# A change to a kernel

A Trainium2 kernel in Tile. Each change is traced through the code before it is run; then its result is given, and at the end why.

## The inputs

From the reference program:

~~~python
D_MODEL = 1024
BATCH = 1
SEQ = 1024
DEPTH = 1
HEAD_DIM = 64
N_HEADS_A = 8
N_KV_A = 2
GQA_GROUP = N_HEADS_A // N_KV_A
N_HEADS_B = 8
WIDTH_A = N_HEADS_A * HEAD_DIM
WIDTH_B = N_HEADS_B * HEAD_DIM
KV_WIDTH_A = N_KV_A * HEAD_DIM
IN_WIDTH = WIDTH_A + 2 * KV_WIDTH_A + 3 * WIDTH_B
D_FF = 2816
CONV_WIDTH = 3
GRID_W = 64
ROPE_THETA = 10000.0
ROPE_AXIS_DIM = HEAD_DIM // 2
Q_BLOCK = 128
DIL_BLOCK = 64
DILATED_PATTERNS = ((128, 1), (512, 4), (2048, 16))
NORM_EPS = 1e-6
NEG_INF = -1e30
kernel_name = "hybrid_gqa_axialrope_dilated_alibi_convffn"
_drawn_inputs = setup_inputs
def setup_inputs(seed: int = 0) -> dict:
    key = jax.random.key(seed)
    ks = jax.random.split(key, 16)
    f32 = jnp.float32
    def gain(k, n):
        return 1.0 + 0.05 * jax.random.normal(k, (n,), f32)
    return {
        "x": jax.random.normal(ks[0], (BATCH, SEQ, D_MODEL), f32),
        "norm1_g": gain(ks[1], D_MODEL),
        "w_in": jax.random.normal(ks[2], (D_MODEL, IN_WIDTH), f32) * D_MODEL ** -0.5,
        "qa_norm_g": gain(ks[3], HEAD_DIM),
        "ka_norm_g": gain(ks[4], HEAD_DIM),
        "qb_norm_g": gain(ks[5], HEAD_DIM),
        "kb_norm_g": gain(ks[6], HEAD_DIM),
        "outa_norm_g": gain(ks[7], WIDTH_A),
        "outb_norm_g": gain(ks[8], WIDTH_B),
        "w_out": jax.random.normal(ks[9], (WIDTH_A + WIDTH_B, D_MODEL), f32) * (WIDTH_A + WIDTH_B) ** -0.5,
        "norm2_g": gain(ks[10], D_MODEL),
        "w_up": jax.random.normal(ks[11], (D_MODEL, 2 * D_FF), f32) * D_MODEL ** -0.5,
        "conv_w": jax.random.normal(ks[12], (CONV_WIDTH, 2 * D_FF), f32) * CONV_WIDTH ** -0.5,
        "conv_b": 0.02 * jax.random.normal(ks[13], (2 * D_FF,), f32),
        "w_down": jax.random.normal(ks[14], (D_FF, D_MODEL), f32) * D_FF ** -0.5,
    }
def setup_inputs(seed=0):
    import zlib
    import numpy as np
    out = dict(_drawn_inputs(seed))
    spreads = {}
    factors = {'conv_b': 4.717}
    for name, (base, spread) in spreads.items():
        noise = np.random.default_rng([zlib.crc32(name.encode()), seed]).standard_normal(out[name].shape)
        drawn = base * np.exp(spread * noise) if base else spread * noise
        out[name] = __import__('jax').numpy.asarray(drawn.astype(out[name].dtype))
    for name, factor in factors.items():
        out[name] = (out[name] * factor).astype(out[name].dtype)
    return out
~~~

## The kernel

This version passes the check below.

~~~python
from contextlib import ExitStack
import numpy as np
import concourse.bass as bass
import concourse.bacc as _bacc
import concourse.tile as _tile
from concourse import mybir
from concourse._compat import with_exitstack
from concourse.bass_utils import run_bass_kernel_spmd as _run
F32 = mybir.dt.float32
F32R = mybir.dt.float32r
BF = mybir.dt.bfloat16
AF = mybir.ActivationFunctionType
OP = mybir.AluOpType
AX = mybir.AxisListType
S = 1024
D = 1024
HD = 64
FF = 2816
NBLK = FF // 128
NPAIR = NBLK
EPS = 1e-6
NEG = -1e30
PATTERNS = ((128, 1), (512, 4), (2048, 16))
O_IDF = 0
O_GA = 128
O_GB = 384
O_CW = 512
O_SM = 688
O_QAB = 832
O_F = O_QAB + 8192
NF = O_F + 9232
R_XT = 0
R_K2A = 16384
R_KHA = R_K2A + 2048
R_VA = R_KHA + 2048
R_W = R_VA + 4096
R_KNA = R_W + 9216
R_IDR = R_W + 10240
NR = R_IDR + 128
SM_SS1 = O_SM
SM_E1 = O_SM + 8
SM_R1 = O_SM + 16
SM_MC = O_SM
SM_G1 = O_SM + 24
SM_T = O_SM + 32
F_RAW = [O_F + 7168, O_F + 7680, O_F + 8192, O_F, O_F + 512]
F_RAW0 = O_F + 3072
F_JNK = O_F + 1024
F_ROPE = O_F + 1536
F_TAB = O_F + 2560
F_SQ = O_F + 3072
F_QN = O_F + 4096
F_T1 = O_F + 5120
F_T2 = O_F + 5632
F_STG = O_F + 6144
F_KR = O_F + 8704
R_QD = R_XT
R_QLN = R_XT + 1024
R_Q2A = R_XT + 2048
R_QLA = R_XT + 3072
R_PH = R_XT + 4096
R_PL = R_XT + 6144
R_VB = R_XT + 8192
R_QLB = (R_XT + 1024, R_XT + 10240)
R_KN = R_XT + 12288
R_SET = (R_W, R_K2A)
R_TAB = (R_XT + 13312, R_XT + 14464)
F_P = O_F
F_OS = O_F + 1536
F_TMX = (O_F + 2560, O_F + 3904)
F_KN = (O_F + 5248, O_F + 5760)
F_VBN = O_F + 6272
F_VCN = O_F + 6784
F_JK2 = (O_F + 7312, O_F + 7568)
F_OSB = O_F + 7824
F_CNT = O_F + 8848
R_WO = [R_W + 8192, R_K2A + 6144, R_W, R_W + 2048, R_W + 4096, R_K2A, R_K2A + 2048, R_K2A + 4096]
F_X = O_F
F_OG = O_F + 2560
F_G2 = O_F + 3584
F_HN = O_F + 4608
F_JK3 = O_F + 7312
F_WOR = [O_F + 5632, O_F + 7824, O_F + 4608]
R_T2 = R_W
R_T3 = R_K2A
R_T4 = R_W + 4096
R_OP = [R_W + 8192, R_W + 9216, R_K2A + 6144, R_K2A + 7168, R_K2A + 4096, R_K2A + 5120]
F_UR = [O_F + 5632, O_F + 6656, O_F + 7680, O_F + 2560]
F_S = [O_QAB + 3072, O_QAB + 3584, O_F + 2048]
F_TA = [O_QAB, O_QAB, O_QAB, O_QAB + 2560]
F_TD = [O_QAB + 512 * i for i in (1, 2, 3, 4)]
F_U2 = O_QAB + 2560
F_U = [O_QAB + 1024 * i for i in (4, 6, 5, 7)]
F_ACC = [O_QAB, O_QAB + 1024, O_F, O_F + 1024, O_F + 3584, O_F + 4608]
R_DA = [R_T2 + 1024 * i for i in range(4)] + [R_K2A + 4096, R_K2A + 5120]
R_DB = [R_T3 + 1024 * i for i in range(4)] + [R_K2A + 6144, R_K2A + 7168]
R_W1 = [R_XT + 2048 * i for i in range(8)] + [R_T4, R_T4 + 2048, R_W + 8192]
F_W0 = F_UR + [O_QAB + 1024 * i for i in (4, 5, 6, 7, 0, 1)] + [O_F]
F_W1 = [O_F + 1024, O_QAB + 2048]
F_DR = F_S + [O_F + 8704]
F_DT = 0
C_A = [O_F + 3584 + 512 * i for i in range(4)]
C_D = [o + 512 * i for o in F_W1 for i in range(2)]
C_B = [F_W0[i] + 512 for i in (4, 5, 6, 7)]
C_C = [F_W0[i] + 512 for i in (8, 9, 10, 0)]
@with_exitstack
def tile_encoder_layer(ctx, tc, x, w_in, gains, outg, norm1_g, norm2_g, w_out, w_up, conv_w, conv_b,
                       w_down, ident, rope, tmx, tbc, cnt, out):
    nc = tc.nc
    pool = ctx.enter_context(tc.tile_pool(name="arena", bufs=1))
    pspool = ctx.enter_context(tc.tile_pool(name="psum", bufs=1, space=bass.MemoryType.PSUM))
    dpool = ctx.enter_context(tc.tile_pool(name="scratch", bufs=1, space=bass.MemoryType.DRAM))
    bigf = pool.tile([128, NF], F32, name="bigf")
    bigr = pool.tile([128, NR], F32R, name="bigr")
    PS = pspool.tile([128, 4096], F32, name="ps")
    kscr = dpool.tile([8, S, HD], F32, name="kscr")
    vscr = dpool.tile([8, S, HD], F32, name="vscr")
    rscr = dpool.tile([8, 128, D], F32, name="rscr")
    gscr = dpool.tile([NBLK // 2, 128, 3584], F32, name="gscr")
    act = nc.scalar.activation
    vec = nc.vector
    gp = nc.gpsimd
    mm = nc.tensor.matmul
    dma = nc.sync.dma_start
    def f(off, n):
        return bigf[:, off:off + n]
    def r(off, n):
        return bigr[:, off:off + n]
    def rf(off, n):
        return bigr[:, off:off + n].bitcast(F32)
    def raw_ap(base, dims):
        return bass.AP(tensor=base.tensor, offset=base.offset,
                       ap=[list(base.ap[0])] + [list(d) for d in dims])
    def fp(off, *dims):
        return raw_ap(bigf[:, off:off + 1], dims)
    def rp(off, *dims):
        return raw_ap(bigr[:, off:off + 1], dims)
    def rfp(off, *dims):
        return raw_ap(bigr[:, off:off + 1].bitcast(F32), dims)
    def pp(off, *dims):
        return raw_ap(PS[:, off:off + 1], dims)
    def bank(i, n=512, o=0):
        return PS[:, 512 * i + o:512 * i + o + n]
    def heads(ap, n):
        return ap.rearrange("p (h d) -> p h d", h=n)
    def tr_r(b, slot, src):
        nc.tensor.transpose(bank(b, 128, 128 * slot).bitcast(F32R), src, r(R_IDR, 128))
    def tr_f(b, slot, src):
        nc.tensor.transpose(bank(b, 128, 128 * slot), src, f(O_IDF, 128))
    def perm_rows(t, b, width):
        rr, c = divmod(b, 2)
        return bass.AP(tensor=t.tensor, offset=t.offset + (512 * c + rr) * width, ap=[[4 * width, 128], [1, width]])
    def bcast(t, n, off=0):
        return bass.AP(tensor=t.tensor, offset=t.offset + off, ap=[[0, 128], [1, n]])
    def newton(dst, v, root, t):
        vec.reciprocal(root, root)
        vec.tensor_tensor(t, root, root, op=OP.mult)
        vec.scalar_tensor_tensor(t, t, -0.5, v, op0=OP.mult, op1=OP.mult)
        vec.scalar_tensor_tensor(dst, t, 1.5, root, op0=OP.add, op1=OP.mult)
    trb = [0]
    def next_tr():
        trb[0] ^= 1
        return 4 + trb[0]
    def evac_split(o, b, n=512):
        act(r(o, n), bank(b, n), AF.Copy)
        vec.tensor_tensor(r(o + 1024, n), bank(b, n), rf(o, n), op=OP.subtract)
    def xt(tt):
        return R_XT + 2048 * tt
    def qab(tt):
        return O_QAB + 1024 * tt
    def fill(dst, n, m, c):
        vec.tensor_scalar(dst, f(O_IDF, m)[:, None, :].to_broadcast([128, n, m]), 0.0, c, op0=OP.mult, op1=OP.add)
    chunks = [(768, 512, "qb"), (1280, 512, "kb"), (512, 256, "kv"), (0, 512, "qa"), (1792, 512, "vb")]
    NW = 40
    def w_raw(j):
        return f(F_RAW0 + 512 * j if j < 8 else F_RAW[(j - 8) % 5], chunks[j // 8][1])
    def w_load(j):
        ci, k = divmod(j, 8)
        c0, n, _ = chunks[ci]
        dma(w_raw(j), w_in[128 * k:128 * k + 128, c0:c0 + n])
    def w_slot(j):
        ci, k = divmod(j, 8)
        return (R_W + 1024 * k, R_K2A + 1024 * k, R_W + 512 * k, R_W + (4096 + 1024 * k if k < 5 else 1024 * (k - 5)),
                R_W + (3072 + 1024 * k if k < 6 else 1024 * (k - 6)))[ci]
    def w_split(j):
        n = chunks[j // 8][1]
        g = f(SM_G1 + j % 8, 1)
        act(r(w_slot(j), n), w_raw(j), AF.Copy, scale=g)
        vec.scalar_tensor_tensor(r(w_slot(j) + n, n), w_raw(j), g, rf(w_slot(j), n), op0=OP.mult, op1=OP.subtract)
        if j >= 8 and j + 5 < NW:
            w_load(j + 5)
    def x_prep(tt):
        for half in range(2):
            b = next_tr()
            for k in range(4):
                tr_f(b, k, f(qab(tt) + 512 * half + 128 * k, 128))
            evac_split(xt(tt) + 512 * half, b)
    def x_ss(tt):
        act(f(F_JNK, 512).bitcast(BF), f(qab(tt), 1024), AF.Square, accum_out=f(SM_SS1 + tt, 1))
        vec.tensor_scalar(f(SM_E1 + tt, 1), f(SM_SS1 + tt, 1), EPS / D, EPS * EPS, op0=OP.mult, op1=OP.add)
    def stage1(ci, tt, b, n):
        kind = chunks[ci][2]
        if kind == "vb":
            return
        nh = 2 if kind == "kv" else 8
        sq = F_SQ + 512 * (n % 2)
        t = SM_T + 32 * (n % 2)
        act(f(sq, nh * 64), bank(b, nh * 64), AF.Square)
        vec.tensor_reduce(f(t, nh), heads(f(sq, nh * 64), nh), axis=AX.X, op=OP.add)
        vec.tensor_scalar(f(t + 8, nh), f(t, nh), 1.0 / HD, f(SM_E1 + tt, 1), op0=OP.mult, op1=OP.add)
        act(f(t + 16, nh), f(t + 8, nh), AF.Sqrt)
    def roped(qn, nh, tt, g, dst):
        n = nh * 64
        gp.tensor_tensor(f(F_TAB, 64), f(F_ROPE + 128 * tt, 64), f(g, 64), op=OP.mult)
        gp.tensor_tensor(f(F_TAB + 64, 64), f(F_ROPE + 128 * tt + 64, 64), f(g + 64, 64), op=OP.mult)
        vec.tensor_tensor(heads(f(F_T1, n), nh), heads(f(qn, n), nh),
                          f(F_TAB, 64)[:, None, :].to_broadcast([128, nh, 64]), op=OP.mult)
        for half in range(2):
            gp.tensor_tensor(fp(F_T2 + 16 * half, [64, nh], [32, 2], [1, 16]),
                             fp(qn + 16 * (1 - half), [64, nh], [32, 2], [1, 16]),
                             fp(F_TAB + 64 + 16 * half, [0, nh], [32, 2], [1, 16]), op=OP.mult)
        vec.tensor_tensor(dst, f(F_T1, n), f(F_T2, n), op=OP.add)
    def stage2(ci, tt, b, n):
        kind = chunks[ci][2]
        stg = F_STG + 512 * (n % 2)
        if kind == "vb":
            act(f(stg, 512), bank(b), AF.Copy, scale=f(SM_R1 + tt, 1))
            dma(vscr[:, 128 * tt:128 * tt + 128, :].rearrange("h p d -> p h d"), heads(f(stg, 512), 8))
            return
        nh = 2 if kind == "kv" else 8
        t = SM_T + 32 * (n % 2)
        qn = F_QN + 512 * (n % 2)
        newton(f(t + 24, nh), f(t + 8, nh), f(t + 16, nh), f(t, nh))
        vec.tensor_tensor(heads(f(qn, nh * 64), nh), heads(bank(b, nh * 64), nh),
                          f(t + 24, nh)[:, :, None].to_broadcast([128, nh, 64]), op=OP.mult)
        if kind == "kv":
            kr = F_KR + 128 * (n % 2)
            kna = R_KNA + 256 * (n % 4)
            roped(qn, 2, tt, O_GA + 128, f(kr, 128))
            kr = heads(f(kr, 128), 2)
            act(rp(kna, [128, 2], [1, 64]), kr, AF.Copy)
            vec.tensor_tensor(rp(kna + 64, [128, 2], [1, 64]), kr, rfp(kna, [128, 2], [1, 64]),
                              op=OP.subtract)
            va = R_VA + 512 * tt
            pv = heads(bank(b, 128, 128), 2)
            act(rp(va, [256, 2], [1, 64]), pv, AF.Copy, scale=f(SM_R1 + tt, 1))
            vec.scalar_tensor_tensor(rp(va + 128, [256, 2], [1, 64]), pv, f(SM_R1 + tt, 1),
                                     rfp(va, [256, 2], [1, 64]), op0=OP.mult, op1=OP.subtract)
        elif kind == "qa":
            roped(qn, 8, tt, O_GA, f(qab(tt), 512))
        else:
            dst, g = (qab(tt) + 512, O_GB) if kind == "qb" else (stg, O_GB + 64)
            gp.tensor_tensor(heads(f(dst, 512), 8), heads(f(qn, 512), 8),
                             f(g, 64)[:, None, :].to_broadcast([128, 8, 64]), op=OP.mult)
            if kind == "kb":
                dma(kscr[:, 128 * tt:128 * tt + 128, :].rearrange("h p d -> p h d"), heads(f(stg, 512), 8))
    def stage3(ci, tt, b, n):
        if chunks[ci][2] != "kv":
            return
        t = next_tr()
        for kv in range(2):
            tr_r(t, kv, r(R_KNA + 256 * (n % 4) + 128 * kv, 128))
        act(rp(R_K2A + 128 * tt, [1024, 2], [1, 128]), heads(bank(t, 256), 2), AF.Copy)
        vec.tensor_copy(rp(R_KHA + 128 * tt, [1024, 2], [1, 128])[0:64], heads(bank(t, 256), 2)[0:64])
    dma(f(O_IDF, 128), ident)
    vec.memset(f(F_STG, 512), 1.0)
    ones = f(F_STG, 512).bitcast(BF)
    def warm(n):
        for i in range(n):
            mm(bank(7), ones[:, 0:128], ones[:, 0:512], start=True, stop=True)
    warm(7)
    for i in range(2):
        dma(f(qab(0) + 512 * i, 512), perm_rows(x, 0, D)[:, 512 * i:512 * i + 512])
    CST = F_TAB + 128
    dma(f(CST, 128)[0:8], norm1_g.rearrange("(k p) -> k p", p=128))
    for j in range(4):
        w_load(j)
    dma(f(qab(1), 1024), perm_rows(x, 1, D))
    for j in range(4, 8):
        w_load(j)
    vec.tensor_copy(r(R_IDR, 128), f(O_IDF, 128))
    nc.tensor.transpose(bank(7, 8), f(CST, 128)[0:8], f(O_IDF, 8)[0:8])
    vec.tensor_copy(f(SM_G1, 8), bank(7, 8))
    x_prep(0)
    warm(0)
    for j in range(8):
        w_split(j)
    x_ss(0)
    x_prep(1)
    x_ss(1)
    for tt in range(2, 8):
        dma(f(qab(tt), 1024), perm_rows(x, tt, D))
    for j in range(8, 13):
        w_load(j)
    for i, o in enumerate((O_GA, O_GA + 128, O_GB, O_GB + 64)):
        dma(f(o, 64), bcast(gains, 64, 64 * i))
    dma(f(F_ROPE, 1024), rope)
    dma(f(CST, 128)[0:88], conv_w[0:88, :])
    dma(f(CST + 128, 128)[0:44], conv_w[88:132, :])
    dma(f(CST + 128, 128)[44:88], conv_b)
    def late_consts():
        for g in (O_GA, O_GB):
            vec.tensor_scalar(f(g, 64), f(g, 64), HD ** -0.5, None, op0=OP.mult)
        for g in (O_GA, O_GA + 128):
            for half in range(2):
                vec.tensor_copy(fp(g + 64 + 16 * half, [32, 2], [1, 16]), fp(g + 16 * (1 - half), [32, 2], [1, 16]))
        t = next_tr()
        for i in range(2):
            nc.tensor.transpose(bank(t, 88, 128 * i), f(CST + 128 * i, 128)[0:88], f(O_IDF, 88)[0:88])
        for i in range(2):
            vec.tensor_copy(f(O_CW + 88 * i, 88), bank(t, 88, 128 * i))
    def fill_a():
        fill(rp(R_VA + 64, [256, 16], [1, 64]), 16, 64, 1.0)
        fill(rp(R_VA + 192, [256, 16], [1, 64]), 16, 64, 0.0)
        for i in range(4):
            vec.tensor_scalar(r(R_KHA + 512 * i, 512)[64:128], f(F_ROPE, 512)[64:128], 0.0, -1.0,
                              op0=OP.mult, op1=OP.add)
    p_n = [0]
    p_ring = [F_P, F_P + 512, F_P + 1024]
    def p_slots():
        i = p_n[0]
        p_n[0] += 1
        return p_ring[i % len(p_ring)], R_PH + 512 * (i % 4), R_PL + 512 * (i % 4)
    def p_split(p, ph, pl, hv, lp):
        if hv:
            vec.tensor_copy(r(ph, 512), f(p, 512))
        else:
            act(r(ph, 512), f(p, 512), AF.Copy)
        (gp if lp else vec).tensor_tensor(r(pl, 512), f(p, 512), rf(ph, 512), op=OP.subtract)
    def q_nat(src, stride, eng, qln=R_QLN):
        q = fp(src, [stride, 8], [1, 64])
        act(rp(R_QD, [128, 8], [64, 2], [1, 64]), fp(src, [stride, 8], [0, 2], [1, 64]), AF.Copy)
        eng.tensor_tensor(rp(qln, [128, 8], [1, 64]), q, rfp(R_QD, [128, 8], [1, 64]), op=OP.subtract)
    def a_prep(g):
        b, kv = divmod(g, 2)
        q2 = R_Q2A + 512 * (g % 2)
        ql = R_QLA + 512 * (g % 2)
        def first():
            if kv == 0:
                q_nat(qab(b), 64, vec)
            t = next_tr()
            for i in range(4):
                tr_r(t, i, r(R_QD + 128 * (4 * kv + i), 128))
            act(r(q2, 512), bank(t), AF.Copy)
        def mx(i):
            for hf in range(2):
                mm(bank(hf), r(q2 + 128 * i, 128), r(R_K2A + 1024 * kv + 512 * hf, 512), start=True, stop=True)
                vec.tensor_reduce(f(SM_MC + 8 * hf + i, 1), bank(hf), axis=AX.X, op=OP.max)
        def last():
            vec.tensor_tensor(rp(R_QLN + 512 * kv + 64, [128, 4]), f(SM_MC, 4), f(SM_MC + 8, 4), op=OP.max)
            t = next_tr()
            for i in range(4):
                tr_r(t, i, r(R_QLN + 128 * (4 * kv + i), 128))
            act(r(ql, 512), bank(t), AF.Copy)
        return [first] + [lambda i=i: mx(i) for i in range(4)] + [last]
    def a_main(g, prep, tail, plan):
        b, kv = divmod(g, 2)
        q2 = R_Q2A + 512 * (g % 2)
        ql = R_QLA + 512 * (g % 2)
        ob = 6 + g % 2
        slots = {}
        def pv(kt):
            _, ph, pl = slots[kt]
            va = R_VA + 512 * kt + 256 * kv
            mm(bank(ob), r(va, 128), r(ph, 512), start=(kt == 0), stop=False)
            mm(bank(ob), r(va + 128, 128), r(ph, 512), start=False, stop=False)
            mm(bank(ob), r(va, 128), r(pl, 512), start=False, stop=(kt == 7))
        for kt in range(8):
            st = 2 + kt % 2
            mm(bank(st), r(R_K2A + 1024 * kv + 128 * kt, 128), r(q2, 512), start=True, stop=False)
            mm(bank(st), r(R_KHA + 1024 * kv + 128 * kt, 128), r(ql, 512), start=False, stop=True)
            p, ph, pl = slots[kt] = p_slots()
            act(f(p, 512), bank(st), AF.Exp)
            p_split(p, ph, pl, kt % 2 == 1, kt % 2 == 0)
            take(prep, plan[kt])
            if tail and kt in (0, 1, 3):
                tail.pop(0)()
            if kt >= 2:
                pv(kt - 2)
        def end():
            pv(7)
            act(f(F_OSB, 512)[0:65], bank(ob)[0:65], AF.Copy)
        return [lambda: pv(6), end, lambda: a_out(g)]
    def o_norm(t, dst, dims):
        b3 = heads(bank(t), 4)
        rec = f(SM_T + 96 + 8 * (t % 2), 4)
        vec.reciprocal(rec, b3[:, :, 64])
        vec.tensor_tensor(fp(dst, *dims), b3[:, :, 0:64], rec[:, :, None].to_broadcast([128, 4, 64]), op=OP.mult)
    def a_out(g):
        b, kv = divmod(g, 2)
        t = next_tr()
        for i in range(4):
            nc.tensor.transpose(bank(t, 65, 128 * i), f(F_OSB + 128 * i, 128)[0:65], f(O_IDF, 65)[0:65])
        o_norm(t, qab(b) + 256 * kv, ([64, 4], [1, 64]))
    def nat_rows(h, t):
        return t[h].rearrange("(t p) d -> p t d", p=128)
    def load_k(h):
        dma(fp(F_KN[h % 2], [64, 8], [1, 64]), nat_rows(h, kscr))
    def load_vc(h):
        dma(fp(F_VCN, [66, 8], [1, 64]), nat_rows(h, vscr))
    def load_v(h):
        for rr in range(4):
            src = bass.AP(tensor=vscr.tensor, offset=vscr.offset + (S * h + 256 * rr) * HD,
                          ap=[[HD, 32], [32 * HD, 8], [1, HD]])
            dma(fp(F_VBN, [64, 8], [1, 64])[32 * rr:32 * rr + 32], src)
    def load_tmx(h):
        dma(f(F_TMX[h % 2], 1344), tmx[h])
    def load_tabs(h):
        gp.dma_start(r(R_TAB[h % 2], 768), tbc[h])
    def v_split(dst, src):
        v3 = fp(src, [64, 8], [1, 64])
        act(rp(dst, [256, 8], [1, 64]), v3, AF.Copy)
        gp.tensor_tensor(rp(dst + 128, [256, 8], [1, 64]), v3, rfp(dst, [256, 8], [1, 64]), op=OP.subtract)
    def sets(h):
        return [R_SET[h % 2] + 1024 * i for i in range(6)]
    def b_split(h):
        k3 = fp(F_KN[h % 2], [64, 8], [1, 64])
        act(rp(R_KN, [128, 8], [1, 64]), k3, AF.Copy)
        gp.tensor_tensor(rp(R_KN + 64, [128, 8], [1, 64]), k3, rfp(R_KN, [128, 8], [1, 64]), op=OP.subtract)
        q_nat(O_QAB + 512 + 64 * h, 1024, gp, R_QLB[h % 2])
        if h < 6:
            load_k(h + 2)
    def b_prep(h):
        k2n, k2c, khn, khc, q2c, qlc = sets(h)
        def trk(hf):
            t = next_tr()
            for i in range(4):
                tr_r(t, i, r(R_KN + 128 * (4 * hf + i), 128))
            act(r(k2c + 512 * hf, 512), bank(t), AF.Copy)
        def cpk(i):
            hf = i % 2
            if i < 2:
                vec.tensor_copy(rp(k2n + 64 * hf, [32, 2], [128, 8], [1, 32]),
                               rfp(k2c + 512 * hf, [256, 2], [32, 8], [1, 32]))
            elif i < 4:
                vec.tensor_copy(r(khc + 512 * hf, 512)[0:64], rf(k2c + 512 * hf, 512)[0:64])
            else:
                vec.tensor_copy(r(khn, 1024)[0:64], rf(k2n, 1024)[0:64])
        def trq(hf):
            t = next_tr()
            for i in range(4):
                tr_r(t, i, r(R_QD + 128 * (4 * hf + i), 128))
            act(r(q2c + 512 * hf, 512), bank(t), AF.Copy)
        def mx(tt):
            rr, c = divmod(tt, 2)
            q = r(q2c + 128 * tt, 128)
            m0 = k2c + 112 * c
            if rr % 3:
                mm(bank(0, 144 * rr), q, rp(m0, [256, rr], [1, 144]), start=True, stop=True)
                mm(bank(0, 432 - 144 * rr, 144 * rr), q, rp(m0 + 256 * (rr + 1), [256, 3 - rr], [1, 144]),
                   start=True, stop=True)
            else:
                mm(bank(0, 432), q, rp(m0 + (256 if rr == 0 else 0), [256, 3], [1, 144]), start=True, stop=True)
            mm(bank(1, 256), q, r(k2c + 256 * rr, 256), start=True, stop=True)
            tmx = F_TMX[h % 2]
            for i, (ps, tab, n) in enumerate((
                    (bank(0, 432), fp(tmx + 384 + 160 * (3 - rr) + 16 * (1 - c), [160, 3], [1, 144]), 432),
                    (bank(1, 256), f(tmx + 128 * (1 - c), 256), 256))):
                junk = f(F_JK2[i], n // 2).bitcast(BF)
                vec.tensor_tensor_reduce(out=heads(junk, 3) if i == 0 else junk, in0=heads(ps, 3) if i == 0 else ps,
                                         in1=tab, scale=1.0, scalar=-3e38, op0=OP.add, op1=OP.max,
                                         accum_out=f(SM_MC + 8 * i + tt, 1))
            if tt == 7 and h < 6:
                load_tmx(h + 2)
        def trl(hf):
            qln = R_QLB[h % 2]
            vec.tensor_tensor(rp(qln + 64 + 512 * hf, [128, 4]), f(SM_MC + 4 * hf, 4), f(SM_MC + 8 + 4 * hf, 4),
                              op=OP.max)
            t = next_tr()
            for i in range(4):
                tr_r(t, i, r(qln + 128 * (4 * hf + i), 128))
            act(r(qlc + 512 * hf, 512), bank(t), AF.Copy)
        L = lambda fn, a: (lambda: fn(a))
        return [L(trq, 0), L(trk, 0), L(trk, 1), L(mx, 0), L(trq, 1), L(mx, 1), L(cpk, 0), L(mx, 2), L(cpk, 1),
                L(mx, 3), L(trl, 0), L(cpk, 2), L(mx, 4), L(cpk, 3), L(mx, 5), L(cpk, 4),
                L(b_split, h + 1) if h < 7 else None, L(mx, 6), L(mx, 7), L(trl, 1)]
    def win(j):
        return min(max(32 * j - 16, 0), 192)
    b_slots = {}
    def b_s(h, s):
        k2n, k2c, khn, khc, q2c, qlc = sets(h)
        tab = R_TAB[h % 2]
        st = 2 + s % 2
        bias = lambda o, rhs, first: mm(o, r(R_IDR, 128), rhs, start=first, stop=False, skip_group_check=True)
        if s < 4:
            n0 = [win(2 * s), win(2 * s + 1)]
            at = [tab + n0[u] - 32 * (2 * s + u) + 32 for u in range(2)]
            if at[0] == at[1]:
                bias(bank(st), rp(at[0], [0, 2], [96, 4], [1, 64]), True)
            else:
                for u in range(2):
                    bias(bank(st, 256, 256 * u), rp(at[u], [96, 4], [1, 64]), u == 0)
            for u in range(2):
                j = 2 * s + u
                o = bank(st, 256, 256 * u)
                mm(o, r(k2n + 128 * j, 128), rp(q2c + n0[u], [256, 4], [1, 64]), start=False, stop=False,
                   skip_group_check=True)
                mm(o, r(khn + 128 * j, 128), rp(qlc + n0[u], [256, 4], [1, 64]), start=False, stop=True,
                   skip_group_check=True)
        else:
            rr = s - 4
            bias(bank(st), rp(tab + 384, [128, 2], [1, 256]), True)
            for u in range(2):
                kc = 256 * rr + 128 * (1 - u)
                o = bank(st, 256, 256 * u)
                mm(o, r(k2c + kc, 128), r(q2c + 256 * rr, 256), start=False, stop=False, skip_group_check=True)
                mm(o, r(khc + kc, 128), r(qlc + 256 * rr, 256), start=False, stop=True, skip_group_check=True)
        p, ph, pl = b_slots[h, s] = p_slots()
        act(f(p, 512), bank(st), AF.Exp)
        if s < 4:
            p_split(p, ph, pl, h == 7 and s % 2 == 0, True)
        else:
            gp.tensor_tensor(heads(f(p, 512), 2), heads(f(p, 512), 2),
                             fp(F_CNT, [128, 2], [1, 256]), op=OP.mult)
    def b_pv(h, s):
        p32, ph, pl = b_slots.pop((h, s))
        for u in range(2):
            if s < 4:
                j = 2 * s + u
                n0 = win(j)
                for v, p in ((0, ph), (128, ph), (0, pl)):
                    for hf in range(2):
                        a, e = max(n0, 128 * hf), min(n0 + 64, 128 * hf + 128)
                        if a < e:
                            mm(pp(512 * (6 + hf) + a - 128 * hf, [128, 4], [1, e - a]), r(R_VB + 256 * j + v, 128),
                               rp(p + 256 * u + a - n0, [64, 4], [1, e - a]),
                               start=((j, v, p) == ((0, 3)[hf], 0, ph)), stop=False, skip_group_check=True)
            else:
                rr = s - 4
                mm(bank(6 + rr // 2, 256, 256 * (rr % 2))[0:65], f(F_VCN + 66 * (2 * rr + 1 - u), 65),
                   f(p32 + 256 * u, 256), start=(rr % 2 == 0 and u == 0), stop=False, skip_group_check=True)
        if s in (2, 3):
            act(fp(F_OS + 128 * (s - 2), [256, 4], [1, 128]), heads(bank(4 + s), 4), AF.Copy)
        if s in (5, 7):
            hf = (s - 5) // 2
            o = f(F_OS + 512 * hf, 512)
            vec.tensor_tensor(o[0:65], bank(6 + hf)[0:65], o[0:65], op=OP.add)
    def b_out(h, hf):
        t = next_tr()
        for i in range(4):
            nc.tensor.transpose(bank(t, 65, 128 * i), f(F_OS + 512 * hf + 128 * i, 128)[0:65], f(O_IDF, 65)[0:65])
        o_norm(t, qab(4 * hf) + 512 + 64 * h, ([1024, 4], [1, 64]))
    def wo_load(k):
        dma(f(F_WOR[k % 3], 1024), w_out[128 * k:128 * k + 128, :])
    def wo_split(k, copy=None):
        raw = f(F_WOR[k % 3], 1024)
        if copy:
            copy(r(R_WO[k], 1024), raw)
        else:
            act(r(R_WO[k], 1024), raw, AF.Copy)
        vec.tensor_tensor(r(R_WO[k] + 1024, 1024), raw, rf(R_WO[k], 1024), op=OP.subtract)
        if k + 3 < 8:
            wo_load(k + 3)
    def seq(i):
        return (0, 4, 1, 5, 2, 3, 6, 7)[i]
    def xs(i):
        return xt((0, 1, 2, 3, 4, 6, 5, 7)[i])
    def x_load(i):
        dma(f(F_X + 1024 * (i % 2), 1024), perm_rows(x, seq(i), D))
    def mix_norm(i, u):
        t = SM_T + 16 * (i % 2) + 8 * u
        o = f(qab(seq(i)) + 512 * u, 512)
        act(f(F_JK3, 256).bitcast(BF), o, AF.Square, accum_out=f(t, 1))
        vec.tensor_scalar(f(t + 1, 1), f(t, 1), 1.0 / 512, EPS, op0=OP.mult, op1=OP.add)
        act(f(t + 2, 1), f(t + 1, 1), AF.Sqrt)
        newton(f(t + 3, 1), f(t + 1, 1), f(t + 2, 1), f(t + 4, 1))
        vec.scalar_tensor_tensor(o, o, f(t + 3, 1), f(F_OG + 512 * u, 512), op0=OP.mult, op1=OP.mult)
    def mix_tr(i, u):
        b = next_tr()
        for k in range(4):
            tr_f(b, k, f(qab(seq(i)) + 512 * u + 128 * k, 128))
        evac_split(xs(i) + 512 * u, b)
    def pj(i, hf):
        return (0, 1, 2, 3, 6, 7)[(2 * i + hf) % 6]
    def proj_out(i, u, hf):
        b = pj(i, hf)
        for k in range(4 * u, 4 * u + 4):
            xh = r(xs(i) + 128 * k, 128)
            xl = r(xs(i) + 1024 + 128 * k, 128)
            wh = r(R_WO[k] + 512 * hf, 512)
            wl = r(R_WO[k] + 1024 + 512 * hf, 512)
            mm(bank(b), xh, wh, start=(k == 0), stop=False)
            mm(bank(b), xh, wl, start=False, stop=False)
            mm(bank(b), xl, wh, start=False, stop=(k == 7))
    def hn(i):
        return F_X if i == 7 else F_HN
    def h2_a(i):
        t = SM_T + 32 + 8 * (i % 2)
        o = qab(seq(i))
        for hf in range(2):
            vec.tensor_tensor(f(o + 512 * hf, 512), bank(pj(i, hf)),
                              f(F_X + 1024 * (i % 2) + 512 * hf, 512), op=OP.add)
        act(f(hn(i), 1024), f(o, 1024), AF.Square, accum_out=f(t, 1))
        vec.tensor_scalar(f(t + 1, 1), f(t, 1), 1.0 / D, EPS, op0=OP.mult, op1=OP.add)
        act(f(t + 2, 1), f(t + 1, 1), AF.Sqrt)
        newton(f(t + 3, 1), f(t + 1, 1), f(t + 2, 1), f(t + 4, 1))
        vec.scalar_tensor_tensor(f(hn(i), 1024), f(o, 1024), f(t + 3, 1), f(F_G2, 1024), op0=OP.mult,
                                 op1=OP.mult)
        dma(rscr[seq(i)], f(o, 1024))
    def h2_b(i, half):
        b = next_tr()
        for k in range(4):
            tr_f(b, k, f(hn(i) + 512 * half + 128 * k, 128))
        pair, x0 = seq(i) % 4, xs(i)
        t1, t2, t3, t4 = [t_raw(n, pair) for n in (1, 2, 3, 4)]
        if seq(i) < 4:
            evac_split(x0 + 512 * half, b)
            act((t1, t4)[half], bank(b), AF.Copy)
        elif half == 0:
            act(t3, bank(b), AF.Copy)
            vec.tensor_tensor(t1, bank(b), t1, op=OP.subtract)
            act(r(x0, 512), t1, AF.Copy)
            gp.tensor_tensor(r(x0 + 1024, 512), t1, rf(x0, 512), op=OP.subtract)
        else:
            evac_split(x0 + 512, b)
            vec.tensor_tensor(t2, bank(b), t1, op=OP.subtract)
            vec.tensor_tensor(t3, bank(b), t3, op=OP.subtract)
            gp.tensor_tensor(t4, t4, t2, op=OP.subtract)
    def t_raw(n, i):
        return f((F_TA[i], qab(i + 4) + 512, qab(i + 4), F_TD[i])[n - 1], 512)
    def t_split(n, i, eng):
        o = (R_T2, R_T3, R_T4)[n - 2] + 1024 * i
        act(r(o, 512), t_raw(n, i), AF.Copy)
        eng.tensor_tensor(r(o + 512, 512), t_raw(n, i), rf(o, 512), op=OP.subtract)
    fills = []
    for c, v in ((64, 1.0), (192, 0.0)):
        for i in range(2):
            fills.append(lambda o=R_VB + 1024 * i + c, v=v: fill(rp(o, [256, 4], [1, 64]), 4, 64, v))
    fills.append(lambda: fill(rp(R_QLB[1] + 64, [128, 8], [1, 64]), 8, 64, 0.0))
    for i in range(4):
        fills.append(lambda o=R_SET[0] + 2048 + 512 * i: vec.tensor_scalar(
            r(o, 512)[64:128], f(O_QAB, 512)[64:128], 0.0, -1.0, op0=OP.mult, op1=OP.add))
    def take(prep, n):
        for _ in range(n):
            if prep:
                p = prep.pop(0)
                if p:
                    p()
    prev = None
    third = []
    prep = [lambda: fill(rp(R_QLN + 64, [128, 8], [1, 64]), 8, 64, 0.0)] + a_prep(0)
    n = 0
    for ci, (c0, ncol, kind) in enumerate(chunks):
        for tt in range(8):
            if ci == 0 and tt < 6:
                x_prep(tt + 2)
                x_ss(tt + 2)
            b = 6 + tt % 2 if kind == "vb" else n % 4
            for k in range(8):
                j = 8 * ci + k
                xh = r(xt(tt) + 128 * k, 128)
                xl = r(xt(tt) + 1024 + 128 * k, 128)
                wh = r(w_slot(j), ncol)
                wl = r(w_slot(j) + ncol, ncol)
                mm(bank(b, ncol), xh, wh, start=(k == 0), stop=False)
                mm(bank(b, ncol), xh, wl, start=False, stop=False)
                mm(bank(b, ncol), xl, wh, start=False, stop=(k == 7))
                if n == 23 and k in (1, 3, 5):
                    w_split(29 + k // 2)
                if n == 31 and k < 7:
                    w_split(33 + k)
            if n == 0:
                late_consts()
            if n == 15:
                fill_a()
            if prev:
                stage2(*prev)
            stage1(ci, tt, b, n)
            third.append((ci, tt, b, n))
            if n >= 3:
                stage3(*third.pop(0))
            for j in {3: (8, 9), 4: (10, 11), 5: (12, 13), 6: (14, 15), 8: (16, 17), 9: (18, 19), 10: (20, 21),
                      11: (22, 23), 12: (24, 25), 13: (26, 27), 14: (28,), 25: (32,)}.get(n, ()):
                w_split(j)
            if n == 8:
                v, rt = f(SM_T + 64, 8), f(SM_T + 72, 8)
                vec.tensor_scalar(v, f(SM_SS1, 8), 1.0 / D, EPS, op0=OP.mult, op1=OP.add)
                act(rt, v, AF.Sqrt)
                newton(f(SM_R1, 8), v, rt, f(SM_T + 80, 8))
            if kind == "vb" and tt >= 2:
                take(prep, (2, 1, 1, 1, 1, 1)[tt - 2])
            prev = (ci, tt, b, n)
            n += 1
    stage2(*prev)
    take(prep, 99)
    load_k(0)
    load_k(1)
    load_v(0)
    gp.memset(fp(F_VCN + 64, [66, 8]), 1.0)
    load_vc(0)
    load_tmx(0)
    load_tmx(1)
    load_tabs(0)
    dma(f(F_CNT, 384), cnt)
    load_tabs(1)
    tail = []
    for g in range(16):
        prep = a_prep(g + 1) if g < 15 else [lambda: b_split(0)] + b_prep(0)
        tail = a_main(g, prep, tail, (4, 4, 2, 2, 3, 2, 2, 2) if g == 15 else (1, 1, 1, 1, 1, 0, 1, 0))
        if g == 5:
            v_split(R_VB, F_VBN)
            load_v(1)
        take(fills, 1)
    for t in tail:
        t()
    take(prep, 99)
    def mixer_out_early(s):
        if s == 0:
            dma(f(F_OG, 1024), bcast(outg, 1024))
            dma(f(F_G2, 1024), bcast(norm2_g, 1024))
        if s == 2:
            for k in range(3):
                wo_load(k)
        if s in (0, 1):
            mix_norm(s, 0)
        if s in (1, 3):
            mix_tr(s // 2, 0)
        if s >= 4:
            wo_split(s - 4, vec.tensor_copy)
        if s == 7:
            proj_out(0, 0, 0)
            proj_out(0, 0, 1)
    lag = 2
    for gs in range(64 + lag + 1):
        h, s = divmod(gs, 8)
        if s == 0:
            prep = b_prep(h + 1) if h < 7 else []
        if gs < 64:
            b_s(h, s)
        take(prep, (5, 3, 3, 3, 2, 2, 2, 0)[s])
        h1, s1 = divmod(gs - lag, 8)
        if 0 <= gs - lag < 64:
            b_pv(h1, s1)
            if s1 == 3 and h1 < 7:
                v_split(R_VB, F_VBN)
                if h1 < 6:
                    load_v(h1 + 2)
            if s1 == 7 and h1 < 7:
                load_vc(h1 + 1)
        h1, s1 = divmod(gs - lag - 1, 8)
        if h1 >= 0 and s1 in (5, 7):
            b_out(h1, (s1 - 5) // 2)
        if s == 7 and h < 6:
            load_tabs(h + 2)
        if h == 7:
            mixer_out_early(s)
    moving = {1: (xt(0), 4096, 1024), 2: (xt(0) + 512, 4096, 1024), 3: (xt(1) + 512, 4096, 1024),
              4: (R_T4, 1024, 512), 5: (xt(1), 4096, 1024), 6: (R_T2, 1024, 512), 7: (R_T3, 1024, 512)}
    order = [(0, 1), (1, 1), (0, 2), (1, 2)] + [(j, n) for j in range(2) for n in (6, 7, 5, 4, 3)] + \
            [(j, n) for j in range(2, NPAIR) for n in (1, 6, 7, 5, 2, 4, 3)]
    def tile_of(j, u):
        return 2 * (j // 2) + u + NBLK * (j % 2)
    def wu_load(j):
        c0 = 128 * tile_of(j, 0)
        for half in range(2):
            src = bass.AP(tensor=w_up.tensor, offset=w_up.offset + c0 + 512 * half * 2 * FF,
                          ap=[[2 * FF, 128], [128 * 2 * FF, 4], [1, 256]])
            dma(heads(f(F_UR[2 * (j % 2) + half], 1024), 4), src)
    def quad(j, u, half):
        return fp(F_UR[2 * (j % 2) + half] + 128 * u, [256, 4], [1, 128])
    sums = [fp(o, [128, 4], [1, 128]) for o in F_S]
    def wu_prep(m):
        if m >= len(order):
            return
        j, n = order[m]
        a11, a12, a21, a22 = quad(j, 0, 0), quad(j, 0, 1), quad(j, 1, 0), quad(j, 1, 1)
        s1, s2, s3 = sums
        if n == 6:
            gp.tensor_tensor(s1, a21, a22, op=OP.add)
            gp.tensor_tensor(s2, s1, a11, op=OP.subtract)
        if n == 7:
            gp.tensor_tensor(s3, a11, a21, op=OP.subtract)
        if n == 5:
            gp.tensor_tensor(s2, a12, s2, op=OP.subtract)
        src = {1: a11, 2: a12, 3: s2, 4: a22, 5: s1, 6: s2, 7: s3}[n]
        o = R_OP[m % 6]
        h3 = rp(o, [128, 4], [1, 128])
        act(h3, src, AF.Copy)
        (gp if n in (2, 4) else vec).tensor_tensor(rp(o + 512, [128, 4], [1, 128]), src, rfp(o, [128, 4], [1, 128]),
                                                   op=OP.subtract)
        if n == 4 and j + 2 < NPAIR:
            wu_load(j + 2)
    def product(m):
        j, n = order[m]
        bx, by, bz, bv = (6, 7, 4, 5) if j % 2 else (0, 1, 2, 3)
        b = {1: bx, 2: bx, 6: by, 7: bz, 4: bz, 5: bv, 3: bv}[n]
        o = R_OP[m % 6]
        base, stride, low = moving[n]
        for k in range(4):
            wh = r(o + 128 * k, 128)
            wl = r(o + 512 + 128 * k, 128)
            th = rp(base + 128 * k, [stride, 4], [1, 128])
            tl = rp(base + low + 128 * k, [stride, 4], [1, 128])
            mm(bank(b), wh, th, start=(k == 0 and n in (1, 5, 6, 7)), stop=False, skip_group_check=True)
            mm(bank(b), wh, tl, start=False, stop=False, skip_group_check=True)
            mm(bank(b), wl, th, start=False, stop=(k == 3), skip_group_check=True)
        ua, ub = F_U[2 * (j % 2)], F_U[2 * (j % 2) + 1]
        add = lambda o, i0, i1: vec.tensor_tensor(f(o, 512), i0, i1, op=OP.add)
        if n == 1:
            act(f(ua, 512), bank(b), AF.Copy)
        elif n == 6:
            add(F_U2, bank(by), f(ua, 512))
            if j < 2:
                act(f(ua, 512), bank(bx), AF.Copy)
        elif n == 7:
            add(ub, bank(b), f(F_U2, 512))
        elif n == 5:
            add(ub + 512, bank(b), f(ub, 512))
        elif n == 2 and j >= 2:
            act(f(ua, 512), bank(b), AF.Copy)
        elif n == 4:
            add(ub, bank(b), f(F_U2, 512))
        elif n == 3:
            add(ua + 512, bank(b), f(F_U2, 512))
    def acc(j, u):
        return F_ACC[(2 * j + u) % 6]
    def conv(j, u):
        c = tile_of(j, u)
        i = F_U[2 * (j % 2) + u]
        a = acc(j, u)
        w = [f(O_CW + 44 * t + c, 1) for t in range(4)]
        act(f(a, 1024), f(i, 1024), AF.Identity, scale=w[1], bias=w[3])
        for w_, o, d, n in ((w[0], 256, 0, 768), (w[0], 1, 768, 255), (w[2], 0, 256, 768), (w[2], 768, 1, 255)):
            vec.scalar_tensor_tensor(f(a + o, n), f(i + d, n), w_, f(a + o, n), op0=OP.mult, op1=OP.add)
    def gate(j, u):
        a, v = acc(j - 1, u), acc(j, u)
        act(f(a, 1024), f(a, 1024), AF.Gelu_apprx_tanh)
        vec.tensor_tensor(f(v, 1024), f(a, 1024), f(v, 1024), op=OP.mult)
    place = {1: 0, 2: 512, 4: 1024, 5: 1536, 6: 2048, 7: 2560, 3: 3072}
    def gate_sums(j):
        e, o = acc(j, 0), acc(j, 1)
        s1, s3 = acc(j - 1, 0), acc(j - 1, 1)
        t = lambda d, a, b, op: gp.tensor_tensor(f(d, 512), f(a, 512), f(b, 512), op=op)
        t(s1, e + 512, o + 512, OP.add)
        t(s1 + 512, s1, e, OP.subtract)
        t(s3, e, e + 512, OP.subtract)
        t(s3 + 512, o, s1 + 512, OP.subtract)
        g = gscr[j // 2]
        dma(g[:, 0:512], f(e, 512))
        dma(g[:, 512:1536], f(o, 1024))
        dma(g[:, 1536:2560], f(s1, 1024))
        dma(g[:, 2560:3584], f(s3, 1024))
    NQ = NBLK // 2
    W1_AT = (2, 4, 6, 8, 10, 12, 14, 16, 18, 19, 20)
    steps = [(n, q) for n in (1, 5, 2, 7, 6, 4, 3) for q in range(NQ)]
    def w0_load(q):
        dma(f(F_W0[q], 1024), w_down[256 * q:256 * q + 128, :])
    def w1_load(q):
        dma(f(F_W1[q % 2], 1024), w_down[256 * q + 128:256 * q + 256, :])
    def w1_split(q):
        raw, o = f(F_W1[q % 2], 1024), R_W1[q]
        act(r(o, 1024), raw, AF.Copy)
        vec.tensor_tensor(r(o + 1024, 1024), raw, rf(o, 1024), op=OP.subtract)
        if q + 2 < NQ:
            w1_load(q + 2)
    def d_load(m):
        if m < len(steps):
            n, q = steps[m]
            dma(f(F_DR[m % 4], 512), gscr[q][:, place[n]:place[n] + 512])
    def d_split(o, raw, eng):
        act(r(o, 512), raw, AF.Copy)
        eng.tensor_tensor(r(o + 512, 512), raw, rf(o, 512), op=OP.subtract)
    def d_prep(m):
        if m >= len(steps):
            return
        n, q = steps[m]
        d_split(R_DA[m % 6], f(F_DR[m % 4], 512), vec)
        b11, b12, tmp = f(F_W0[q], 512), f(F_W0[q] + 512, 512), f(F_DT, 512)
        def whole(u):
            o = R_W1[q] + 512 * u
            gp.tensor_tensor(tmp, rf(o, 512), rf(o + 1024, 512), op=OP.add)
        if n == 5:
            vec.tensor_tensor(b11, b12, b11, op=OP.subtract)
        elif n == 7:
            whole(1)
            vec.tensor_tensor(b12, tmp, b12, op=OP.subtract)
        elif n in (6, 4):
            whole(n == 6)
            vec.tensor_tensor(b11, tmp, b11, op=OP.subtract)
        if n not in (2, 3):
            d_split(R_DB[m % 6], b12 if n == 7 else b11, vec)
    def o_rows(tt, hf):
        return perm_rows(out, tt, D)[:, 512 * hf:512 * hf + 512]
    def r_rows(tt, hf):
        return rscr[tt][:, 512 * hf:512 * hf + 512]
    def down(m):
        n, q = steps[m]
        a = R_DA[m % 6]
        b, low = {2: (R_W1[q], 1024), 3: (R_W1[q] + 512, 1024)}.get(n, (R_DB[m % 6], 512))
        for t in range(4):
            o = bank(t if n in (1, 2, 6, 3) else 4 + t)
            ah, al = r(a + 128 * t, 128), r(a + 512 + 128 * t, 128)
            mm(o, ah, r(b, 512), start=(q == 0 and n != 2), stop=False, skip_group_check=True)
            mm(o, ah, r(b + low, 512), start=False, stop=False, skip_group_check=True)
            mm(o, al, r(b, 512), start=False, stop=(q == NQ - 1), skip_group_check=True)
            if q == NQ - 1:
                d_out(n, t, o)
    stage = [F_W0[i] + 512 for i in (1, 2, 3)]
    def residual(c, tt, hf):
        x = f(stage[tt % 3], 512)
        dma(x, r_rows(tt, hf))
        gp.tensor_tensor(f(c, 512), f(c, 512), x, op=OP.add)
    def d_out(n, t, b):
        ca, cb, cc, cd = [f(c[t], 512) for c in (C_A, C_B, C_C, C_D)]
        add = lambda d, i0, i1: vec.tensor_tensor(d, i0, i1, op=OP.add)
        if n == 1:
            act(ca, b, AF.Copy)
        elif n == 5:
            act(cd, b, AF.Copy)
        elif n == 7:
            act(cb, b, AF.Copy)
            add(cc, b, cd)
        elif n == 6:
            add(ca, b, ca)
            for c in (cc, cb, cd):
                vec.tensor_tensor(c, c, ca, op=OP.add)
            residual(C_C[t], 4 + t, 1)
            dma(o_rows(4 + t, 1), cc)
            residual(C_B[t], 4 + t, 0)
            residual(C_D[t], t, 1)
        elif n == 4:
            add(cb, b, cb)
            dma(o_rows(4 + t, 0), cb)
        elif n == 3:
            add(cd, b, cd)
            dma(o_rows(t, 1), cd)
    def first_out(t):
        o = f(F_W0[t] + 512, 512)
        dma(o, r_rows(t, 0))
        vec.tensor_tensor(o, bank(t), o, op=OP.add)
        dma(o_rows(t, 0), o)
    for k in range(4, 8):
        wo_split(k)
    x_load(0)
    x_load(1)
    mix_norm(0, 1)
    mix_norm(1, 1)
    mix_tr(0, 1)
    for i in range(8):
        if i < 7:
            proj_out(i + 1, 0, 0)
            mix_tr(i + 1, 1)
            proj_out(i + 1, 0, 1)
        if 0 < i < 7:
            h2_b(i - 1, 0)
        proj_out(i, 1, 0)
        if 0 < i < 7:
            h2_b(i - 1, 1)
        proj_out(i, 1, 1)
        if i < 6:
            mix_norm(i + 2, 0)
            mix_tr(i + 2, 0)
            mix_norm(i + 2, 1)
        h2_a(i)
        if i < 6:
            x_load(i + 2)
        if i == 6:
            wu_load(0)
            wu_load(1)
        if i == 7:
            for m in range(4):
                wu_prep(m)
            for n in (2, 3):
                for q in range(2):
                    t_split(n, q, gp)
    h2_b(6, 0)
    product(0)
    h2_b(6, 1)
    h2_b(7, 0)
    product(1)
    h2_b(7, 1)
    wu_prep(4)
    wu_prep(5)
    for n in (2, 3, 4):
        for q in range(0 if n == 4 else 2, 4):
            t_split(n, q, vec)
    for m in range(2, len(order)):
        j, n = order[m]
        product(m)
        wu_prep(m + 4)
        if n == 3:
            conv(j, 0)
            conv(j, 1)
            if j % 2:
                gate(j, 0)
                gate(j, 1)
                gate_sums(j)
        if j == NPAIR - 1:
            if n == 5:
                for q in range(4):
                    w0_load(q)
                    d_load(q)
            if n == 4:
                d_prep(0)
                d_load(4)
            if n == 3:
                d_prep(1)
                d_prep(2)
                d_load(5)
                d_load(6)
    for q in range(4, NQ):
        w0_load(q)
    w1_load(0)
    w1_load(1)
    for m in range(len(steps)):
        n, q = steps[m]
        down(m)
        d_prep(m + 3)
        d_load(m + 7)
        if m in W1_AT:
            w1_split(W1_AT.index(m))
        if n == 7 and q in (5, 6, 7, 8):
            first_out(q - 5)
def _tables():
    ln = {0: np.float32(NEG), 1: np.float32(0.0), 2: np.float32(np.log(2.0)), 3: np.float32(np.log(3.0))}
    def count(d):
        n = np.zeros(d.shape, np.int64)
        for w, s in PATTERNS:
            n += (d % s == 0) & (np.abs(d) <= w // 2)
        return n
    def bias(d, n):
        base = np.select([n == i for i in range(4)], [ln[i] for i in range(4)]).astype(np.float32)
        out = np.empty((8,) + d.shape, np.float32)
        for h in range(8):
            out[h] = np.where(n > 0, -np.float32(2.0 ** -(h + 1)) * np.abs(d).astype(np.float32) + base, NEG)
        return out
    p = np.arange(128)
    tok = 4 * (p % 32) + p // 32
    m = np.arange(384) - 128
    d = np.concatenate([4 * m] + [4 * m[112:272] + i for i in (-3, -2, -1, 1, 2, 3)])[None, :] - 4 * p[:, None]
    tmx = bias(d, count(d))
    rr, m = np.divmod(np.arange(384), 96)
    d = (4 * (m - 32) + rr)[None, :] - tok[:, None]
    tb = bias(d, ((d % 4 != 0) & (np.abs(d) <= 64)).astype(np.int64))
    d = 4 * (np.arange(384)[None, :] - 128 - p[:, None])
    cnt = count(d).astype(np.float32)
    tbc = np.concatenate([tb, bias(d, np.minimum(count(d), 1))], axis=2)
    q = np.arange(8)[None, :]
    t = (4 * (128 * (q % 2) + p[:, None]) + q // 2).astype(np.float32)
    inv = np.float32(10000.0) ** (-np.arange(0, 32, 2, dtype=np.float32) / np.float32(32))
    ar = np.floor(t / 64)[..., None] * inv
    ac = (t % 64)[..., None] * inv
    rope = np.concatenate([np.cos(ar), np.cos(ar), np.cos(ac), np.cos(ac),
                           -np.sin(ar), np.sin(ar), -np.sin(ac), np.sin(ac)], axis=-1).astype(np.float32)
    return np.eye(128, dtype=np.float32), rope.reshape(128, 1024), tmx, tbc, cnt
def kernel(x, norm1_g, w_in, qa_norm_g, ka_norm_g, qb_norm_g, kb_norm_g, outa_norm_g, outb_norm_g,
           w_out, norm2_g, w_up, conv_w, conv_b, w_down):
    a = lambda v: np.ascontiguousarray(np.asarray(v))
    ident, rope, tmx, tbc, cnt = _tables()
    arrays = {
        "x": a(x).reshape(S, D), "w_in": a(w_in),
        "gains": np.concatenate([a(qa_norm_g), a(ka_norm_g), a(qb_norm_g), a(kb_norm_g)]),
        "outg": np.concatenate([a(outa_norm_g), a(outb_norm_g)]),
        "norm1_g": a(norm1_g), "norm2_g": a(norm2_g), "w_out": a(w_out), "w_up": a(w_up),
        "conv_w": a(conv_w).reshape(132, 128), "conv_b": a(conv_b).reshape(44, 128), "w_down": a(w_down),
        "ident": ident, "rope": rope, "tmx": tmx, "tbc": tbc, "cnt": cnt,
    }
    nc = _bacc.Bacc("TRN2", target_bir_lowering=False, num_devices=1)
    aps = {k: nc.dram_tensor(k, v.shape, mybir.dt.from_np(v.dtype), kind="ExternalInput").ap()
           for k, v in arrays.items()}
    out = nc.dram_tensor("out_0_dram", (S, D), F32, kind="ExternalOutput").ap()
    with _tile.TileContext(nc) as tc:
        tile_encoder_layer(tc, out=out, **aps)
    res = _run(nc, [arrays], core_ids=[0])
    return res.results[0]["out_0_dram"].reshape(1, S, D)
~~~

## The check

Each version is built for the chip and then run in the instruction-level simulator with its race detector on. The run must end, and the outputs must be finite and agree with the reference within bounds. A version can fail by a data race, a semaphore race, a deadlock, NaN or inf, wrong values, a read of memory that it has not written, or a refusal by the build. The simulator fills memory that was never written with NaN and refuses most reads of bytes that still belong to an earlier tile. Tile gives a tile its slot at its first write; tiles of one tag take their slots in the order in which the code first writes them, while other ready work may be reordered; a deadlock over slots is found when the kernel is built.

## Change 1, to the kernel above

~~~diff
--- before.py
+++ after.py
@@ -282,7 +282,7 @@
     nc.tensor.transpose(bank(7, 8), f(CST, 128)[0:8], f(O_IDF, 8)[0:8])
     vec.tensor_copy(f(SM_G1, 8), bank(7, 8))
     x_prep(0)
-    warm(0)
+    warm(2)
     for j in range(8):
         w_split(j)
     x_ss(0)
~~~

### Trace

1. The single hunk turns `warm(0)` after `x_prep(0)` into `warm(2)`. Two more `mm(bank(7), ones[:, 0:128], ones[:, 0:512], start=True, stop=True)` are traced. They write PSUM bank 7 and read `ones`, a BF view of `f(F_STG, 512)`. No tag, semaphore or shape changes.

2. Operand legality: the stationary operand is 128 partitions by 128 bf16 columns and the moving one is 512 bf16 columns. The output is 512 fp32, exactly one 2 KiB bank. These are the shapes of the seven matmuls that `warm(7)` issues, and both operands are SBUF and bf16, so the build has nothing to refuse.

3. Bank 7 before the new writes: `nc.tensor.transpose(bank(7, 8), ...)` writes columns 0 to 7, and `vec.tensor_copy(f(SM_G1, 8), bank(7, 8))` reads them. Could a new matmul overwrite the gains first? The copy is traced ahead of `warm(2)`, so the write-after-read on `PS` is tracked and gets a wait. The gains in SM_G1 are intact, and two engines do not meet in the bank.

4. Bank 7 after the new writes: `x_prep` uses banks 4 and 5, since `next_tr` returns 4 or 5. The projections use `n % 4` until kind "vb", where `b = 6 + tt % 2`. Bank 7 is next used at tt=1, n=33, where k=0 has `start=True` over 512 columns. That overwrites whatever the warm-up left. Nothing reads the warm-up result.

5. What does `ones` hold at the new place? `vec.memset(f(F_STG, 512), 1.0)` fills O_F+6144 to O_F+6655. As bf16, each fp32 1.0 is the pair 0x0000, 0x3F80: values 0 and 1. The first `warm(7)` reads these.

6. Between the two calls come the weight loads. `w_raw(j)` for j<8 is `F_RAW0 + 512 * j` with F_RAW0 = O_F+3072. j=0 is at 3072, j=3 at 4608, j=5 at 5632, and j=6 at 3072+3072 = 6144, which is F_STG. j=7 is at 6656. `for j in range(4, 8): w_load(j)` is traced before `warm(2)`, so `w_load(6)` has replaced the ones with `w_in[768:896, 768:1280]`.

7. Is that a race? The DMA write waits for `warm(7)` to finish reading, and the new matmuls wait for the DMA because the overlap on `bigf` is tracked. `w_split(6)` only reads these bytes, as the matmuls do. The next write to F_STG is from stage2 of "kb", tracked against the matmuls too. So the order is fixed: the new matmuls read w_in data on every schedule.

8. The values read: `ones[:, 0:512]` covers fp32 words 0 to 255 of that slot. Each word of w_in, a normal draw scaled by 2^-5, is split into two bf16. The high half is an ordinary small weight. The low half is the low 16 mantissa bits, read as sign, 8 exponent bits and 7 mantissa bits. These bits are near uniform, so the exponent field is 0xFF in about 1 of 256. Over 128 x 256 low halves that gives about 128 elements that are NaN or inf in the moving operand. The stationary operand has 64 low halves per partition, 8192 in all, so about 32 more.

9. The effect: a NaN in the stationary operand at one row poisons a full output row, and one in the moving operand a full column. Large exponents also give products near or past the fp32 range. Much of bank 7 becomes NaN or inf after either new matmul, whatever the schedule.

10. Does it reach the output? By step 4 it does not: the `start=True` matmul in bank 7 overwrites it. Only a finiteness test on instruction data along the way can catch it, and the check's failures include values that are not finite on the way.

11. The rest: w_split of j=0 to 7 reads unchanged raw data, and the two matmuls only add PE time before them. No slots or space change.

12. Weighing: races, deadlock, build and wrong values all close. One certain event remains, NaN and inf in the operands and result of the two warm-up matmuls, because F_STG and `w_raw(6)` share bytes. The forecast is that non-finite values stop the run at this point; the reservation is that the result is dead, so a check of outputs alone would pass.

Verdict before the run: it produces NaN or inf (chance of passing: 17 in 100).

### Result

The version produced NaN or inf.

~~~text
NonfiniteError: bigf_63 has 130 nan elements, 0.1983642578125%
~~~

## Trying a fix

Steps 6 and 8 found it. The message's 130 nan elements in `bigf_63` are 0.1983642578125% of 65536, that is the 128 by 512 bf16 view `ones[:, 0:512]`, which by `warm(2)` holds `w_raw(6)`. The ones need bytes that stay untouched until then.

~~~diff
--- before.py
+++ after.py
@@ -264,6 +264,6 @@
         vec.tensor_copy(rp(R_KHA + 128 * tt, [1024, 2], [1, 128])[0:64], heads(bank(t, 256), 2)[0:64])
     dma(f(O_IDF, 128), ident)
-    vec.memset(f(F_STG, 512), 1.0)
-    ones = f(F_STG, 512).bitcast(BF)
+    vec.memset(f(F_JNK, 512), 1.0)
+    ones = f(F_JNK, 512).bitcast(BF)
     def warm(n):
         for i in range(n):
~~~

`F_JNK` spans O_F+1024 to O_F+1535. Before `warm(2)` no load touches it: `CST` starts at O_F+2688 and the raw weights at O_F+3072. Its first other writer, `x_ss(0)`, is traced after `warm(2)` and waits for the matmul reads; it never reads the bytes. Both warm-ups then read 0 and 1. `F_STG` is fully written before each use. No space is added, so little risk remains. Chance of passing: 96 in 100.

The patched version passed the check.

The run confirms that the check passes once the view lies on bytes that no load touches before `warm(2)`. It does not show what a chip does, as the patched version was not run on one. The patch cures the fault: both added warm-ups stay in place and read the memset's values. It gives up no part of the change. The only new order is that `x_ss(0)`, which writes its discarded squares there, waits for their reads.

## Why change 1 failed

The rule comes from the message: non-finite data in an operand that a matmul reads stops the run, even where the product is dead. A view such as `ones` names bytes, not values, and tracked order only fixes which write is seen last.

Before the change these lines were safe because `warm(7)` stands ahead of every weight load and `warm(0)` issues no matmul.

On a chip (not run) the output would not be harmed by the code: bank 7 is next written by a 512-column matmul with `start=True`, before anything reads it. Only the checker objects.

The trace in hindsight. Steps 6 and 8 decided it, and step 7 rightly closed the race. The estimate in step 8 of about 128 bad elements in the moving operand fits the count reported. One false count there: "about 32 more". `ones[:, 0:128]` lies inside `ones[:, 0:512]`, so those 32 are among the 128, not further elements. The bank and slot numbers in steps 4 and 6 recount correctly. The result settles the reservation in step 12: the simulator objects to non-finite data in an operand even though the product is dead. Step 12's forecast of a stop at this point had rested on the wording of the check, which did not say that operands are tested. The patched version bears this out: only the bytes behind the view moved, and the run passed.

To carry over. When a call that reads a scratch view is added or moved later, compute the view's offset and check every write in between, by a load or by an engine, for the same bytes, also where the result is discarded; fp32 data read as bf16 can yield NaN from its low halves.
